# A change to a kernel

A Trainium2 kernel in raw Bass for eight cores. Each change is traced through the code before it is run; then its result is given, and at the end why.

## The inputs

From the reference program:

~~~python
D_MODEL = 1024
BATCH = 32
SEQ = 2048
DEPTH = 1
DEC_BATCH = 32
DEC_SEQ = 64
PAST_LEN = 4096
CHUNK = 64
N_HEADS = 8
HEAD_DIM = 64
ATT_DIM = N_HEADS * HEAD_DIM
BAND_CHUNKS = 8
BAND_PAST = BAND_CHUNKS * CHUNK
MAX_REL = 128
CONV_DIM = 512
CONV_W = 3
D_FF = -(-8 * D_MODEL // (3 * 256)) * 256
IN_DIM = 3 * CONV_DIM + 3 * ATT_DIM + 2 * D_MODEL
RMS_EPS = 1e-6
NEG_INF = -1e30
def setup_inputs(seed: int = 0) -> dict:
    key = jax.random.key(seed)
    ks = jax.random.split(key, 20)
    kv_rows = min(BAND_PAST, PAST_LEN)
    n = jax.random.normal
    f32 = jnp.float32
    return {
        "x_prompt": n(ks[0], (BATCH, SEQ, D_MODEL), f32),
        "x_sample": n(ks[1], (DEC_BATCH, DEC_SEQ, D_MODEL), f32),
        "state_conv": n(ks[2], (DEPTH, DEC_BATCH, CONV_W - 1, CONV_DIM), f32),
        "cache_k": n(ks[3], (DEPTH, DEC_BATCH, kv_rows, N_HEADS, HEAD_DIM), f32),
        "cache_v": n(ks[4], (DEPTH, DEC_BATCH, kv_rows, N_HEADS, HEAD_DIM), f32),
        "g_mix": 1.0 + 0.1 * n(ks[5], (DEPTH, D_MODEL), f32),
        "w_in": n(ks[6], (DEPTH, D_MODEL, IN_DIM), f32) * D_MODEL ** -0.5,
        "w_conv": n(ks[7], (DEPTH, CONV_W, CONV_DIM), f32) * CONV_W ** -0.5,
        "w_conv_out": n(ks[8], (DEPTH, CONV_DIM, D_MODEL), f32) * CONV_DIM ** -0.5,
        "rel_bias": 0.5 * n(ks[9], (DEPTH, N_HEADS, 2 * MAX_REL + 1), f32),
        "w_attn_out": n(ks[10], (DEPTH, ATT_DIM, D_MODEL), f32) * ATT_DIM ** -0.5,
        "w_out": n(ks[11], (DEPTH, D_MODEL, D_MODEL), f32) * D_MODEL ** -0.5,
        "g_ffn": 1.0 + 0.1 * n(ks[12], (DEPTH, D_MODEL), f32),
        "w_ff1": n(ks[13], (DEPTH, D_MODEL, D_FF), f32) * D_MODEL ** -0.5,
        "w_ff3": n(ks[14], (DEPTH, D_MODEL, D_FF), f32) * D_MODEL ** -0.5,
        "w_ff2": n(ks[15], (DEPTH, D_FF, D_MODEL), f32) * D_FF ** -0.5,
        "g_final": 1.0 + 0.1 * n(ks[16], (D_MODEL,), f32),
    }
~~~

## The kernel

This version passes the check below. Parts that the changes do not touch are left out, as marked.

~~~python
import numpy as np
from contextlib import ExitStack
import concourse.bass as bass
import concourse.mybir as mybir
from concourse.bass_utils import run_bass_kernel_spmd
F32 = mybir.dt.float32
BF16 = mybir.dt.bfloat16
AF = mybir.ActivationFunctionType
ALU = mybir.AluOpType
NCORES = 8
D = 1024
DFF = 2816
NH = 8
CD = 512
AD = 512
IN_DIM = 5120
SEQ = 2048
PB = 4
SB = 4
SL = 64
KVR = 512
NS = 4
NSCR = 5
EPS = 1e-6
NEG = -1e30
NT = PB * 4 + 1
LAST = NT - 1
KG = [(0, 8), (8, 8), (16, 6)]
RING = (0, 1, 2)
PAIRS = ((3, 4), (5, 6))
OBANK = 7
FIRST_HALVES = 4
LAST_HALVES = 2
class Tile2:
    def __init__(self, h, width, base=0):
        self.h = h
        self.width = width
        self.base = base
    def ap(self, off, dims, p0=0, pn=128):
        return bass.AP(self.h, p0 * self.width + self.base + off, [[self.width, pn]] + [list(d) for d in dims])
# ... lines 41 to 60 left out
def unit_uses():
    out = [(0, "q"), (0, "k")]
    for t in range(NT):
        for name, *_ in unit_table():
            ahead = name in ("q", "k")
            if not ahead or t + 1 < NT:
                out.append((t + ahead, name))
    return out
def kept_in(ui):
    return (2, 1, 0, 1, 2)[ui % 5]
def is_prompt(t):
    return t < LAST
def stores_kv(t):
    return t == LAST or t % 4 == 3
def subs(t):
    return 4 if t < LAST else 2
def cols(t):
    return 128 * subs(t)
def heads(t):
    return 8 * subs(t)
def first_block(t, i):
    return max(0, 4 - (t % 4) * 4 - i // 8) if is_prompt(t) else 0
def dense_table():
    out = [("conv", 0, 0)]
    for c in range(4):
        out += [("conv", c, 1), ("conv", c + 1, 0) if c < 3 else ("g", 0), ("conv", c, 2)]
    return out + [("g", m) for m in range(1, 16)]
DENSE = dense_table()
HALVES = 2 * len(DENSE) + 8
def halves_by(t, i, part):
    n = heads(t) + 3
    if i < 0:
        return FIRST_HALVES
    return FIRST_HALVES + (HALVES - FIRST_HALVES - LAST_HALVES) * (2 * i + part + 1) // (2 * n)
def dense_between(x0, x1):
    return [DENSE[x // 2] for x in range(x0, min(x1, 2 * len(DENSE))) if x % 2]
def co_between(x0, x1):
    return [x - 2 * len(DENSE) for x in range(max(x0, 2 * len(DENSE)), x1)]
def plan_groups():
    order, bank, before = {}, {}, {}
    holder = [None] * 8
    at = [0]
    count = [0]
    def book(key, banks):
        bank[key] = banks[0]
        before[key] = [holder[b] for b in banks if holder[b] is not None]
        for b in banks:
            holder[b] = key
    def end(key):
        count[0] += 1
        order[key] = count[0]
    def whole(key, ring=range(8)):
        at[0] = (at[0] + 1) % len(ring)
        book(key, (ring[at[0]],))
        end(key)
    def dense(t, x0, x1):
        for x in range(x0, x1):
            if x >= 2 * len(DENSE):
                whole(("co", t, x - 2 * len(DENSE)), RING)
                continue
            kind, *rest = DENSE[x // 2]
            key = (kind, t, *rest)
            if x % 2 == 0:
                at[0] = (at[0] + 1) % 3
                book(key, (RING[at[0]],))
            else:
                end(key)
    def keys(t, part):
        for m in part:
            whole(("k", t, m))
    for sub in range(4):
        whole(("t1", 0, sub))
    for m in range(4):
        whole(("q", 0, m))
    keys(0, range(4))
    for sub in range(4):
        whole(("v", 0, sub))
    for t in range(NT):
        n, ahead = heads(t), t + 1 < NT
        dense(t, 0, FIRST_HALVES)
        for i in range(n + 3):
            if i < n:
                book(("s", t, i), PAIRS[i % 2])
                end(("s", t, i))
            dense(t, halves_by(t, i - 1, 1), halves_by(t, i, 0))
# ... lines 146 to 155 left out
            if i >= 10 and (i - 10) % 8 == 0:
                whole(("ot", t, (i - 10) // 8), RING)
        dense(t, HALVES - LAST_HALVES, HALVES)
        if ahead:
            for sub in range(subs(t + 1)):
                whole(("t1", t + 1, sub))
        for m in range(8):
            whole(("ao", t, m))
        if ahead:
            for m in range(4):
                whole(("q", t + 1, m))
        for sub in range(subs(t)):
            for hf in range(2):
                whole(("wo", t, sub, hf))
            if sub >= 2:
                whole(("t2", t, sub - 2))
        if ahead:
            keys(t + 1, (0, 1))
        whole(("t2", t, subs(t) - 2))
        if ahead:
            keys(t + 1, (2,))
        whole(("t2", t, subs(t) - 1))
        if ahead:
            keys(t + 1, (3,))
            if stores_kv(t + 1):
                for sub in range(subs(t + 1)):
                    whole(("ks", t + 1, sub))
        for i in range(11):
            for jj in range(4):
                whole(("f", t, i, jj))
        for hf in range(2):
            for sub in range(subs(t)):
                book(("f2", t, hf, sub), (hf * 4 + sub,))
                end(("f2", t, hf, sub))
        if ahead:
            for sub in range(subs(t + 1)):
                whole(("v", t + 1, sub))
    return order, bank, before
def plan_scratch():
    slot, before, nth = {}, {}, {}
    holder = [None] * NSCR
    count = [0] * NSCR
    def book(key):
        s = len(slot) % NSCR
        slot[key] = s
        before[key] = holder[s]
        holder[s] = key
        if key[0] in ("ks", "vs"):
            count[s] += 1
            nth[key] = count[s]
    for t in range(NT):
        ahead = t + 1 < NT and stores_kv(t + 1)
        for c in range(4):
            book(("cc", t, c))
# ... lines 210 to 212 left out
        if ahead:
            for sub in range(subs(t + 1)):
                book(("ks", t + 1, sub))
        for c in range(22):
            book(("silu", t, c))
# ... lines 218 to 221 left out
def build_program():
    nc = bass.Bass("TRN2", target_bir_lowering=False)
    def din(name, shape):
        return nc.dram_tensor(name, shape, F32, kind="ExternalInput")
    def dout(name, shape):
        return nc.dram_tensor(name, shape, F32, kind="ExternalOutput")
# ... lines 228 to 247 left out
    ks = dout("ks", [SB, KVR, AD])
    vs = dout("vs", [SB, KVR, AD])
    units = unit_table()
    NU = len(units)
    unit_no = {u[0]: i for i, u in enumerate(units)}
    wsc = nc.dram_tensor("wsc", [NU, 128, 4096], BF16, kind="Internal")
# ... lines 254 to 263 left out
    order, bank, bank_before = plan_groups()
    slot, slot_before, slot_nth = plan_scratch()
    with ExitStack() as es:
        def sbt(name, shape, dtp):
            width = int(np.prod(shape[1:]))
            return Tile2(es.enter_context(nc.sbuf_tensor(name, shape, dtp)), width)
        xbuf = [sbt(f"xbuf{i}", [128, 4, 1024], F32) for i in range(2)]
        xcache = Tile2(xbuf[1].h.bitcast(BF16), 8192)
        xn = [sbt(f"xn{i}", [128, 1024], BF16) for i in range(4)]
        xnT = sbt("xnT", [128, 8, 512], BF16)
        xnT2 = sbt("xnT2", [128, 8, 512], BF16)
        qT = sbt("qT", [128, 4, 512], BF16)
# ... lines 276 to 283 left out
        arena_h = es.enter_context(nc.sbuf_tensor("arena", [128, 8192], F32))
        arena = Tile2(arena_h, 8192)
        arena_bf = Tile2(arena_h.bitcast(BF16), 16384)
        near = sbt("near", [128, NH, 256], F32)
        far = sbt("far", [128, NH], F32)
        cut = sbt("cut", [1, 192], BF16)
        P = [sbt(f"P{i}", [128, 640], BF16) for i in range(2)]
        PT = [sbt(f"PT{i}", [128, 640], BF16) for i in range(2)]
# ... lines 292 to 298 left out
        gfin = sbt("gfin", [128, 1024], F32)
        ident = sbt("ident", [128, 128], BF16)
        gmixc = sbt("gmixc", [128, 8], F32)
        gffnc = sbt("gffnc", [128, 8], F32)
        wcT = sbt("wcT", [128, 3, 4], F32)
        mhalf = sbt("mhalf", [128, 1], F32)
        stats = [[sbt(f"st{n}_{s}", [128, 4], F32) for s in range(4)] for n in range(3)]
        ps_h = es.enter_context(nc.psum_tensor("ps", [128, 4096], F32))
        psf = [Tile2(ps_h, 4096, 512 * i) for i in range(8)]
        psb = [Tile2(ps_h.bitcast(BF16), 8192, 1024 * i) for i in range(8)]
        def sem(name):
            return es.enter_context(nc.semaphore(name))
        group_done = sem("group_done")
        f2_done = sem("f2_done")
        init_done = sem("init_done")
        ident_done = sem("ident_done")
        sq_done, eps_done, rstd_done = sem("sq_done"), sem("eps_done"), sem("rstd_done")
        xn_done, xnT_done = sem("xn_done"), sem("xnT_done")
        q_done, k_done, ks_done, v_done, vs_done = sem("q_done"), sem("k_done"), sem("ks_done"), sem("v_done"), sem("vs_done")
        cc_done, u_done, tap_done, z_done = sem("cc_done"), sem("u_done"), sem("tap_done"), sem("z_done")
        prefix_done = sem("prefix_done")
        vmix_done = sem("vmix_done")
        gate_done = sem("gate_done")
        max_done, p_done = sem("max_done"), sem("p_done")
        near_done, bias_done = sem("near_done"), sem("bias_done")
        pt_dve_done, pt_act_done = sem("pt_dve_done"), sem("pt_act_done")
        rsum_done, o_done, oT_done = sem("rsum_done"), sem("o_done"), sem("oT_done")
        ma_done, mb_done, merged_done = sem("ma_done"), sem("mb_done"), sem("merged_done")
        x1_done, silu_done, h_done, x2_done, y_done = sem("x1_done"), sem("silu_done"), sem("h_done"), sem("x2_done"), sem("y_done")
        keep_sem = [sem(f"wkeep{i}") for i in range(NS)]
        w_sem = [sem(f"wload{i}") for i in range(NS)]
        cast_sem = [sem(f"wcast{i}") for i in range(NS)]
        x_sem = [sem(f"xload{i}") for i in range(8)]
        g_sem, gfin_sem, taps_sem = [sem("gmix"), sem("gffn")], sem("gfin"), sem("taps")
        near_sem, far_sem = sem("bias_near"), sem("bias_far")
        su_sem = [sem(f"sample_u{c}") for c in range(4)]
        cache_sem = [sem(f"cache{i}") for i in range(2)]
        kv_sem = [sem(f"kvstore{i}") for i in range(NSCR)]
        cs_sem = sem("convstore")
        pk_sem = [sem("ksthrough"), sem("vsthrough")]
        y_sem = [sem(f"ystore{i}") for i in range(8)]
        norm_number, xn_number = {}, {}
        for sub in range(4):
# ... lines 342 to 348 left out
        def xn_no(kind, t, sub):
            return xn_number[kind, t, sub]
        def kv_no(t, sub):
            return 4 * ([x for x in range(NT) if stores_kv(x)].index(t)) + sub + 1
        def unit_count(t, i):
            return 32 * t + i + 1
        def two_back(t, i):
            if i >= 2:
                return t, i - 2
            return (t - 1, heads(t - 1) + i - 2) if t else None
        def wait_group(e, kind, key):
            e.wait_ge(group_done, order[(kind,) + tuple(key)])
        def wait_transposed(e, t, i):
            e.wait_ge(pt_act_done if i % 2 else pt_dve_done, 16 * t + i // 2 + 1)
        def wait_evicted(e, key):
            kind, t = key[0], key[1]
            if kind == "t1":
                e.wait_ge(xnT_done, xn_no(0, t, key[2]))
            elif kind == "t2":
                e.wait_ge(xnT_done, xn_no(1, t, key[2]))
            elif kind == "q":
                e.wait_ge(q_done, 4 * t + key[2] + 1)
            elif kind == "k":
                e.wait_ge(k_done, 4 * t + key[2] + 1)
            elif kind == "ks":
                e.wait_ge(ks_done, kv_no(t, key[2]))
            elif kind == "v":
                if stores_kv(t):
                    e.wait_ge(vs_done, kv_no(t, key[2]))
                else:
                    e.wait_ge(v_done, 4 * t + key[2] + 1)
            elif kind == "conv":
                e.wait_ge([cc_done, u_done, z_done][key[3]], 4 * t + key[2] + 1)
            elif kind == "g":
                e.wait_ge(gate_done, 16 * t + key[2] + 1)
            elif kind == "s":
                e.wait_ge(p_done, unit_count(t, key[2]))
            elif kind == "pt":
                wait_transposed(e, t, key[2])
            elif kind == "pv":
                e.wait_ge(o_done, 4 * t + key[2] + 1)
            elif kind == "ot":
# ... lines 391 to 402 left out
        def wait_bank(e, key):
            for old in bank_before[key]:
                wait_evicted(e, old)
        def wait_scratch(e, key):
            old = slot_before[key]
            if old is None:
                return
            kind, t = old[0], old[1]
            if kind in ("ks", "vs"):
                e.wait_ge(kv_sem[slot[old]], 16 * slot_nth[old])
            elif kind == "cc":
                e.wait_ge(u_done, 4 * t + old[2] + 1)
            elif kind == "acc":
                e.wait_ge(z_done, 4 * t + old[2] + 1)
            elif kind == "mb":
                e.wait_ge(merged_done, 8 * t + old[2] + 1)
            elif kind == "silu":
                e.wait_ge(h_done, 22 * t + old[2] + 1)
        def w_ap(t, name, kc, c0, n):
            return wring[use_no[t, name] % NS].ap(kc * units[unit_no[name]][2] + c0, [[1, n]])
        def wait_weights(e, t, name):
            wait_unit_loaded(e, use_no[t, name])
        def wait_unit_loaded(e, n):
            cast, k = arrival[n]
            e.wait_ge(cast_sem[n % NS] if cast else w_sem[n % NS], 16 * k)
        def wait_slot(e, n):
            if n >= NS:
                wait_unit_used(e, n - NS)
                if n - NS in keeping:
                    e.wait_ge(keep_sem[n % NS], 16 * keeping[n - NS])
        def unit_end(t, name):
            if name == "q":
                return ("q", t, 3)
            if name == "k":
                return ("ks", t, subs(t) - 1) if stores_kv(t) else ("k", t, 3)
            if name == "v":
                return ("v", t, subs(t) - 1)
# ... lines 440 to 449 left out
            return ("f2part", t, int(name[3]), int(name[5]))
        def wait_unit_used(e, n):
            end = unit_end(*uses[n])
            if end[0] != "f2part":
                e.wait_ge(group_done, order[end])
            elif end[3] == 2:
                wait_group(e, "f2", (end[1], end[2], subs(end[1]) - 1))
            else:
                e.wait_ge(f2_done, 2 * (2 * end[1] + end[2]) + end[3] + 1)
        def cur_buf(t):
            return t % 2
        def key_tile(t, cur):
            if not is_prompt(t):
                return kTs, 256
            return kT[cur_buf(t) if cur else 1 - cur_buf(t)], 512
        def cache_keys(pair, odd):
            return Tile2(kT[odd].h, 2048) if pair == 0 else Tile2(xcache.h, 8192, 2048 * odd)
        def cache_values(pair, odd):
            return Tile2(va[odd].h, 2048) if pair == 0 else Tile2(xcache.h, 8192, 4096 + 2048 * odd)
        allow = nc.allow_non_contiguous_dma(reason="small one-time / strided loads")
        allow.__enter__()
        def sync_program(e):
            load_x(e, 0)
            e.dma_start(out=gmixc.ap(0, [[1, 8]]), in_=bass.AP(g_mix, 0, [[8, 128], [1, 8]])).then_inc(g_sem[0], 16)
            e.dma_start(out=wcT.ap(0, [[1, 12]]), in_=bass.AP(w_conv, 0, [[12, 128], [1, 12]])).then_inc(taps_sem, 16)
            e.dma_start(out=near.ap(0, [[1, 2048]]), in_=bass.AP(bias_near, 0, [[2048, 128], [1, 2048]])).then_inc(near_sem, 16)
            e.dma_start(out=far.ap(0, [[1, 8]]), in_=bass.AP(bias_far, 0, [[8, 128], [1, 8]])).then_inc(far_sem, 16)
            e.dma_start(out=gffnc.ap(0, [[1, 8]]), in_=bass.AP(g_ffn, 0, [[8, 128], [1, 8]])).then_inc(g_sem[1], 16)
            e.dma_start(out=gfin.ap(0, [[1, 1024]]), in_=bass.AP(g_fin, 0, [[0, 128], [1, 1024]])).then_inc(gfin_sem, 16)
            for n, (t, name) in enumerate(uses):
                if name == "g1" and t + 1 < NT:
# ... lines 481 to 487 left out
        def load_prefixes(e):
            e.wait_ge(z_done, 4 * LAST)
            e.wait_ge(cs_sem, 16 * 16)
            for c in range(4):
                e.dma_start(out=ubuf[c].ap(0, [[66, SB], [1, 2]]),
                            in_=bass.AP(sconv, c * 1024, [[8, 128], [2, SB], [1, 2]])).then_inc(su_sem[c], 16)
        def load_x(e, t):
            p = t % 2
            for sub in range(subs(t)):
                if t >= 2:
                    e.wait_ge(y_sem[4 * p + sub], 16 * ((t - 2) // 2 + 1))
                if is_prompt(t):
                    src = bass.AP(xp, ((t // 4) * SEQ + (t % 4) * 512 + sub * 128) * D, [[D, 128], [1, D]])
                else:
                    src = bass.AP(xs, sub * 128 * D, [[D, 128], [1, D]])
                e.dma_start(out=xbuf[p].ap(sub * 1024, [[1, 1024]]), in_=src).then_inc(x_sem[4 * p + sub], 16)
        def unit_place(n):
            ui = unit_no[uses[n][1]]
            return ui, units[ui][1] * units[ui][2]
        def keep_weights(e, n):
            ui, sz = unit_place(n)
            wait_unit_loaded(e, n)
            e.dma_start(out=bass.AP(wsc, ui * 128 * 4096, [[4096, 128], [1, sz]]),
                        in_=wring[n % NS].ap(0, [[1, sz]])).then_inc(keep_sem[n % NS], 16)
        def load_weights(e, n):
            ui, sz = unit_place(n)
            wait_slot(e, n)
            e.wait_ge(keep_sem[kept_at[ui] % NS], 16 * keeping[kept_at[ui]])
            e.dma_start(out=wring[n % NS].ap(0, [[1, sz]]),
                        in_=bass.AP(wsc, ui * 128 * 4096, [[4096, 128], [1, sz]])).then_inc(w_sem[n % NS], 16)
        def pool_rstd(e, kind, t):
            for sub in range(subs(t)):
                st, k = stats[kind][sub], norm_number[kind, t, sub]
                e.wait_ge(sq_done, k)
                e.tensor_scalar(out=st.ap(1, [[1, 1]]), in0=st.ap(0, [[1, 1]]), scalar1=EPS, scalar2=None,
                                op0=ALU.add).then_inc(eps_done, 1)
                e.wait_ge(eps_done, k)
                e.tensor_tensor(out=st.ap(2, [[1, 1]]), in0=st.ap(1, [[1, 1]]), in1=mhalf.ap(0, [[1, 1]]),
                                op=ALU.pow).then_inc(rstd_done, 1)
        def pool_cast(e, n0, n1):
            for n in range(n0, n1):
                if not arrival[n][0]:
                    continue
                ui, sz = unit_place(n)
                wait_slot(e, n)
                e.dma_start(out=wring[n % NS].ap(0, [[1, sz]]),
                            in_=bass.AP(wu, ui * 128 * 4096, [[4096, 128], [1, sz]])).then_inc(cast_sem[n % NS], 16)
        def pool_cache(e, pair):
            e.dma_start(out=vmix.ap(pair * 512, [[1, 512]], p0=0, pn=64),
                        in_=bass.AP(cv, ((2 * pair + 1) * KVR + KVR - SL) * AD, [[AD, 64], [1, AD]])).then_inc(cache_sem[pair], 16)
            for odd in range(2):
                src = (2 * pair + odd) * 128 * 2048
                e.dma_start(out=cache_keys(pair, odd).ap(0, [[1, 2048]]),
                            in_=bass.AP(ckT, src, [[2048, 128], [1, 2048]])).then_inc(cache_sem[pair], 16)
                e.dma_start(out=cache_values(pair, odd).ap(0, [[1, 2048]]),
                            in_=bass.AP(cvr, src, [[2048, 128], [1, 2048]])).then_inc(cache_sem[pair], 16)
# ... lines 544 to 609 left out
        def pe_transposes(e, kind, t, sub):
            key = (("t1", "t2")[kind], t, sub)
            b = bank[key]
            e.wait_ge(xn_done, xn_no(kind, t, sub))
            wait_bank(e, key)
            for kc in range(8):
                ins = e.transpose(out=psb[b].ap(kc * 128, [[1, 128]]), in_=xn[sub].ap(kc * 128, [[1, 128]]),
                                  identity=ident.ap(0, [[1, 128]]))
            ins.then_inc(group_done, 1)
        def pe_feature_group(e, key, t, name, c0, rhs, nk):
            b = bank[key]
            wait_bank(e, key)
            for kc in range(nk):
                ins = e.matmul(psf[b].ap(0, [[1, cols(t)]]), lhsT=w_ap(t, name, kc, c0, 128),
                               rhs=rhs.ap(kc * 512, [[1, cols(t)]]), start=(kc == 0), stop=(kc == nk - 1))
            ins.then_inc(group_done, 1)
        def pe_token_group(e, key, t, name, sub, lhs):
            b = bank[key]
            wait_bank(e, key)
            for kc in range(8):
                ins = e.matmul(psf[b].ap(0, [[1, 512]]), lhsT=lhs.ap(kc * 512 + sub * 128, [[1, 128]]),
                               rhs=w_ap(t, name, kc, 0, 512), start=(kc == 0), stop=(kc == 7))
            ins.then_inc(group_done, 1)
        def pe_dense(e, t, x0, x1):
            for x in range(x0, x1):
# ... lines 635 to 651 left out
                if x % 2:
                    ins.then_inc(group_done, 1)
        def pe_cut(e, out):
            e.matmul(out, lhsT=cut.ap(0, [[1, 128]], pn=1), rhs=cut.ap(128, [[1, 64]], pn=1), start=False, stop=True,
                     skip_group_check=True)
        def pe_scores(e, t, i):
# ... lines 658 to 664 left out
            if is_prompt(t):
# ... lines 666 to 672 left out
                e.matmul(psf[b + 1].ap(0, [[1, n]]), lhsT=q, rhs=own.ap(hc * stride, [[1, n]], p0=hp, pn=64),
                         start=True, stop=True).then_inc(group_done, 1)
            else:
                q_even = qT.ap(hc * 512 + sub * 128, [[1, 64]], p0=hp, pn=64)
# ... lines 677 to 682 left out
                e.matmul(psf[b].ap(64, [[1, 448]], p0=64, pn=64), lhsT=q_odd,
                         rhs=odd.ap(hc * 512, [[1, 448]], p0=hp, pn=64), start=True, stop=True)
                e.matmul(psf[b + 1].ap(0, [[1, 128]], p0=0, pn=64), lhsT=q_even,
                         rhs=own.ap(hc * stride + 128 * sub, [[1, 128]], p0=hp, pn=64), start=True, stop=True)
                e.matmul(psf[b + 1].ap(0, [[1, 64]], p0=64, pn=64), lhsT=q_odd,
                         rhs=odd.ap(hc * 512 + 448, [[1, 64]], p0=hp, pn=64), start=True, stop=True)
                e.matmul(psf[b + 1].ap(64, [[1, 64]], p0=64, pn=64), lhsT=q_odd,
                         rhs=own.ap(hc * stride + 128 * sub + 64, [[1, 64]], p0=hp, pn=64),
                         start=True, stop=True).then_inc(group_done, 1)
        def pe_transpose_p(e, t, i):
            key = ("pt", t, i)
            e.wait_ge(p_done, unit_count(t, i))
            for j in range(first_block(t, i), 5):
                ins = e.transpose(out=psb[bank[key]].ap(j * 128, [[1, 128]]), in_=P[i % 2].ap(j * 128, [[1, 128]]),
                                  identity=ident.ap(0, [[1, 128]]))
            ins.then_inc(group_done, 1)
        def pe_values(e, t, i):
            sub, h = i // 8, i % 8
# ... lines 701 to 704 left out
            if is_prompt(t):
                for j in range(first_block(t, i), 5):
                    v = va[cur_buf(t)] if j >= 4 - sub else va[1 - cur_buf(t)]
                    ins = e.matmul(psf[OBANK].ap(h * 64, [[1, 64]]), lhsT=pt.ap(j * 128, [[1, 128]]),
                                   rhs=v.ap((sub + j) % 4 * 512 + h * 64, [[1, 64]]),
                                   start=(j == first_block(t, i)), stop=(j == 4), skip_group_check=True)
            else:
                even, odd = cache_values(sub, 0), cache_values(sub, 1)
                for j in range(5):
                    v = even.ap(j * 512 + h * 64, [[1, 64]]) if j < 4 else vas.ap(sub * 512 + h * 64, [[1, 64]])
                    e.matmul(psf[OBANK].ap(h * 64, [[1, 64]], p0=0, pn=64), lhsT=pt.ap(j * 128, [[1, 64]]), rhs=v,
                             start=(j == 0), stop=(j == 4), skip_group_check=True)
                out = psf[OBANK].ap(h * 64, [[1, 64]], p0=64, pn=64)
                for j in range(5):
                    v = odd.ap(j * 512 + h * 64, [[1, 64]]) if j < 4 else vmix.ap(sub * 512 + h * 64, [[1, 64]])
                    ins = e.matmul(out, lhsT=pt.ap(j * 128 + 64, [[1, 64]]), rhs=v, start=(j == 0), stop=(j == 4),
                                   skip_group_check=True)
            ins.then_inc(group_done, 1)
        def pe_out_transposes(e, t, sub):
            key = ("ot", t, sub)
            e.wait_ge(o_done, 4 * t + sub + 1)
            wait_bank(e, key)
            for hc in range(4):
                ins = e.transpose(out=psb[bank[key]].ap(hc * 128, [[1, 128]]), in_=osb[sub % 2].ap(hc * 128, [[1, 128]]),
                                  identity=ident.ap(0, [[1, 128]]))
            ins.then_inc(group_done, 1)
        def pe_keys(e, t, part):
            for m in part:
                pe_feature_group(e, ("k", t, m), t, "k", m * 128, xnT, 8)
        def tensor_program(e):
            e.wait_ge(ident_done, 1)
            e.wait_ge(init_done, 6)
            for sub in range(4):
                pe_transposes(e, 0, 0, sub)
            e.wait_ge(xnT_done, xn_no(0, 0, 3))
            wait_weights(e, 0, "q")
            for m in range(4):
                pe_feature_group(e, ("q", 0, m), 0, "q", m * 128, xnT, 8)
            wait_weights(e, 0, "k")
            pe_keys(e, 0, range(4))
            wait_weights(e, 0, "v")
            for sub in range(4):
                pe_token_group(e, ("v", 0, sub), 0, "v", sub, xnT)
            for t in range(NT):
                n, ahead = heads(t), t + 1 < NT
                pe_dense(e, t, 0, FIRST_HALVES)
                e.wait_ge(q_done, 4 * t + 4)
                e.wait_ge(k_done, 4 * t + 4)
                for i in range(n + 3):
                    if i < n:
# ... lines 755 to 761 left out
                    if i == 2:
                        e.wait_ge(v_done, 4 * t + subs(t))
                        if not is_prompt(t):
                            e.wait_ge(vmix_done, 2)
# ... lines 766 to 775 left out
                for m in range(8):
                    pe_feature_group(e, ("ao", t, m), t, "ao", m * 128, oT, 4)
                if ahead:
                    wait_weights(e, t + 1, "q")
                    e.wait_ge(xnT_done, xn_no(0, t + 1, subs(t + 1) - 1))
                    for m in range(4):
                        pe_feature_group(e, ("q", t + 1, m), t + 1, "q", m * 128, xnT, 8)
                wait_weights(e, t, "wo0")
                wait_weights(e, t, "wo1")
                e.wait_ge(merged_done, 8 * t + 8)
                for sub in range(subs(t)):
                    for hf in range(2):
                        pe_token_group(e, ("wo", t, sub, hf), t, f"wo{hf}", sub, merged)
                    if sub >= 2:
                        pe_transposes(e, 1, t, sub - 2)
                if ahead:
                    wait_weights(e, t + 1, "k")
                    pe_keys(e, t + 1, (0, 1))
                pe_transposes(e, 1, t, subs(t) - 2)
                if ahead:
                    pe_keys(e, t + 1, (2,))
                pe_transposes(e, 1, t, subs(t) - 1)
                if ahead:
                    pe_keys(e, t + 1, (3,))
                    if stores_kv(t + 1):
                        for sub in range(subs(t + 1)):
                            pe_token_group(e, ("ks", t + 1, sub), t + 1, "k", sub, xnT)
                e.wait_ge(xnT_done, xn_no(1, t, subs(t) - 1))
                for i in range(11):
                    wait_weights(e, t, f"ff{i}")
                    for jj in range(4):
                        pe_feature_group(e, ("f", t, i, jj), t, f"ff{i}", jj * 128, xnT2, 8)
                e.wait_ge(h_done, 22 * t + 22)
                for hf in range(2):
                    for kg, (k0, nk) in enumerate(KG):
                        wait_weights(e, t, f"w2_{hf}_{kg}")
                        for sub in range(subs(t)):
                            key = ("f2", t, hf, sub)
                            if kg == 0:
                                wait_bank(e, key)
                            for kc in range(nk):
                                ins = e.matmul(psf[bank[key]].ap(0, [[1, 512]]),
                                               lhsT=arena_bf.ap((k0 + kc) * 512 + sub * 128, [[1, 128]]),
                                               rhs=w_ap(t, f"w2_{hf}_{kg}", kc, 0, 512),
                                               start=(kg == 0 and kc == 0), stop=(kg == 2 and kc == nk - 1))
                            if kg == 2:
                                ins.then_inc(group_done, 1)
                        if kg < 2:
                            ins.then_inc(f2_done, 1)
                if ahead:
                    wait_weights(e, t + 1, "v")
                    for sub in range(subs(t + 1)):
                        pe_token_group(e, ("v", t + 1, sub), t + 1, "v", sub, xnT)
        def act_square(e, kind, t, sub):
            if kind == 1 and t + 1 < NT and sub < subs(t + 1):
                wait_group(e, "t1", (t + 1, sub))
            elif kind == 0 and t > 1:
                wait_group(e, "t2", (t - 2, sub))
            e.activation(out=xn[sub].ap(0, [[1, 1024]]), in_=xbuf[t % 2].ap(sub * 1024, [[1, 1024]]), func=AF.Square,
                         scale=1.0 / 32, accum_out=stats[kind][sub].ap(0, [[1, 1]])).then_inc(sq_done, 1)
        def act_scale(e, kind, t, sub):
            e.wait_ge(rstd_done, norm_number[kind, t, sub])
            e.activation(out=xn[sub].ap(0, [[1, 1024]]), in_=xbuf[t % 2].ap(sub * 1024, [[1, 1024]]), func=AF.Copy,
                         scale=stats[kind][sub].ap(2, [[1, 1]])).then_inc(xn_done, 1)
        def act_evictions(e, t, x0, x1):
            for kind, *rest in dense_between(x0, x1):
                if kind == "conv" and rest[1] == 0:
# ... lines 843 to 845 left out
                    wait_group(e, "conv", (t, c, 0))
                    e.activation(out=scr[slot[key]].ap(0, [[1, cols(t)]]),
                                 in_=psf[bank["conv", t, c, 0]].ap(0, [[1, cols(t)]]), func=AF.Copy).then_inc(cc_done, 1)
                if kind == "g":
                    m = rest[0]
                    wait_group(e, "g", (t, m))
                    e.activation(out=arena.ap(m * 512, [[1, cols(t)]]), in_=psf[bank["g", t, m]].ap(0, [[1, cols(t)]]),
                                 func=AF.Tanh, scale=0.5).then_inc(gate_done, 1)
        def act_exp(e, t, i):
# ... lines 855 to 866 left out
        def act_transposed(e, t, i):
            n0 = 128 * first_block(t, i)
            if two_back(t, i):
                wait_group(e, "pvh", two_back(t, i))
            wait_group(e, "pt", (t, i))
            e.activation(out=PT[i % 2].ap(n0, [[1, 640 - n0]]), in_=psb[bank["pt", t, i]].ap(n0, [[1, 640 - n0]]),
                         func=AF.Copy).then_inc(pt_act_done, 1)
        def act_out(e, t, sub):
            wait_group(e, "ot", (t, sub))
            e.activation(out=oT.ap(sub * 128, [[512, 4], [1, 128]]),
                         in_=psb[bank["ot", t, sub]].ap(0, [[128, 4], [1, 128]]), func=AF.Copy).then_inc(oT_done, 1)
        def act_queries(e, t):
            for m in range(4):
                wait_group(e, "q", (t, m))
                e.activation(out=qT.ap(m * 512, [[1, cols(t)]]), in_=psf[bank["q", t, m]].ap(0, [[1, cols(t)]]),
                             func=AF.Copy, scale=0.125).then_inc(q_done, 1)
        def store_kv(e, t, sub, key, dst_p, dst_s):
            i, n = slot[key], slot_nth[key]
            if n > 1:
                e.wait_ge(kv_sem[i], 16 * (n - 1))
            if is_prompt(t):
                e.dma_start(out=bass.AP(dst_p, ((t // 4) * KVR + sub * 128) * AD, [[AD, 128], [1, AD]]),
                            in_=scr[i].ap(0, [[1, 512]])).then_inc(kv_sem[i], 16)
            else:
                e.dma_start(out=bass.AP(dst_s, (2 * sub * KVR + KVR - SL) * AD, [[KVR * AD, 2], [AD, 64], [1, AD]]),
                            in_=scr[i].ap(0, [[1, 512]])).then_inc(kv_sem[i], 16)
        def act_norm_ahead(e, t, i):
            S = subs(t + 1)
# ... lines 895 to 905 left out
        def scalar_program(e):
# ... lines 907 to 912 left out
            for t in range(NT):
                ahead = t + 1 < NT
                if 2 <= t < 2 + 2 * SB:
                    s = (t - 2) // 2
                    dst, src, done = ((ks, ck, pk_sem[0]), (vs, cv, pk_sem[1]))[t % 2]
                    if s:
                        e.wait_ge(done, 16 * s)
# ... lines 920 to 922 left out
                act_evictions(e, t, 0, FIRST_HALVES)
                if stores_kv(t):
                    for sub in range(subs(t)):
                        e.wait_ge(vs_done, kv_no(t, sub))
                        store_kv(e, t, sub, ("vs", t, sub), vp, vs)
                for i in range(n + 3):
# ... lines 929 to 935 left out
                    if ahead:
                        act_norm_ahead(e, t, i)
                act_evictions(e, t, halves_by(t, n + 2, 0), HALVES)
                act_out(e, t, subs(t) - 1)
                if ahead:
                    act_queries(e, t + 1)
                for sub in range(subs(t)):
                    e.wait_ge(x1_done, 8 * t + 2 * sub + 2)
                    act_square(e, 1, t, sub)
                    act_scale(e, 1, t, sub)
                if ahead and stores_kv(t + 1):
                    for sub in range(subs(t + 1)):
                        key = ("ks", t + 1, sub)
                        wait_scratch(e, key)
                        wait_group(e, "ks", (t + 1, sub))
                        e.activation(out=scr[slot[key]].ap(0, [[1, 512]]), in_=psf[bank[key]].ap(0, [[1, 512]]),
                                     func=AF.Copy).then_inc(ks_done, 1)
                    for sub in range(subs(t + 1)):
                        e.wait_ge(ks_done, kv_no(t + 1, sub))
                        store_kv(e, t + 1, sub, ("ks", t + 1, sub), kp, ks)
                for i in range(11):
                    for cc in range(2):
                        key = ("silu", t, 2 * i + cc)
                        wait_scratch(e, key)
                        wait_group(e, "f", (t, i, cc))
                        e.activation(out=scr[slot[key]].ap(0, [[1, cols(t)]]),
                                     in_=psf[bank["f", t, i, cc]].ap(0, [[1, cols(t)]]), func=AF.Silu).then_inc(silu_done, 1)
                for sub in range(subs(t)):
                    e.wait_ge(x2_done, 8 * t + subs(t) + sub + 1)
                    act_square(e, 2, t, sub)
        def dve_xnT(e, kind, t, sub):
            key = (("t1", "t2")[kind], t, sub)
            g = gffnc if kind else gmixc
            e.wait_ge(group_done, order[key])
            e.tensor_tensor(out=(xnT2 if kind else xnT).ap(sub * 128, [[512, 8], [1, 128]]), in0=psb[bank[key]].ap(0, [[128, 8], [1, 128]]),
                            in1=g.ap(0, [[1, 8], [0, 128]]), op=ALU.mult).then_inc(xnT_done, 1)
        def dve_max(e, t, i):
# ... lines 973 to 983 left out
            e.tensor_reduce(out=negmax[i % 2].ap(0, [[1, 1]]), in_=psf[bank["s", t, i]].ap(s0 + 128 * j0, [[1, 640 - 128 * j0]]),
                            axis=mybir.AxisListType.X, op=ALU.max, negate=True).then_inc(max_done, 1)
        def dve_transposed(e, t, i):
            n0 = 128 * first_block(t, i)
            if two_back(t, i):
                wait_group(e, "pvh", two_back(t, i))
            wait_group(e, "pt", (t, i))
            e.tensor_copy(out=PT[i % 2].ap(n0, [[1, 640 - n0]]),
                          in_=psb[bank["pt", t, i]].ap(n0, [[1, 640 - n0]])).then_inc(pt_dve_done, 1)
        def dve_normalize(e, t, sub):
            e.wait_ge(p_done, unit_count(t, 8 * sub + 7))
            if 4 * t + sub >= 1:
                e.wait_ge(o_done, 4 * t + sub)
            e.reciprocal(out=rsum.ap(0, [[1, 8]]), in_=sums[sub % 2].ap(0, [[1, 8]])).then_inc(rsum_done, 1)
            if 4 * t + sub >= 2:
                wait_group(e, "ot", (t, sub - 2) if sub >= 2 else (t - 1, sub + 2))
            wait_group(e, "pv", (t, sub))
            e.wait_ge(rsum_done, 4 * t + sub + 1)
            e.tensor_tensor(out=osb[sub % 2].ap(0, [[64, 8], [1, 64]]), in0=psf[OBANK].ap(0, [[64, 8], [1, 64]]),
                            in1=rsum.ap(0, [[1, 8], [0, 64]]), op=ALU.mult).then_inc(o_done, 1)
        def dve_conv_step(e, t, c, step):
# ... lines 1005 to 1036 left out
            else:
                e.wait_ge(tap_done, 3 * k)
                wait_group(e, "conv", (t, c, 2))
                e.tensor_tensor(out=zT.ap(c * 512, [[1, cols(t)]]), in0=psf[bank["conv", t, c, 2]].ap(0, [[1, cols(t)]]),
                                in1=sa.ap(0, [[1, cols(t)]]), op=ALU.mult).then_inc(z_done, 1)
        def dve_conv(e, t, at, x, most):
            done = dense_between(0, x)
            while most and at < 20 and ("conv", at // 5, 2 if at % 5 == 4 else 1) in done:
                dve_conv_step(e, t, at // 5, at % 5)
                at, most = at + 1, most - 1
            return at
        def dve_gate_a(e, t, x0, x1):
            for m in co_between(x0, x1):
                a = arena.ap(m * 512, [[1, cols(t)]])
                e.wait_ge(gate_done, 16 * t + 16)
                wait_group(e, "co", (t, m))
                e.scalar_tensor_tensor(out=a, in0=a, scalar=1.0, in1=psf[bank["co", t, m]].ap(0, [[1, cols(t)]]),
                                       op0=ALU.add, op1=ALU.mult).then_inc(ma_done, 1)
        def dve_keys(e, t, part):
            own, stride = key_tile(t, True)
            for m in part:
                wait_group(e, "k", (t, m))
                e.tensor_copy(out=own.ap(m * stride, [[1, cols(t)]]),
                              in_=psf[bank["k", t, m]].ap(0, [[1, cols(t)]])).then_inc(k_done, 1)
        def dve_values(e, t, sub):
            v = va[cur_buf(t)] if is_prompt(t) else vas
            b = bank["v", t, sub]
            wait_group(e, "v", (t, sub))
            if not is_prompt(t):
                e.tensor_copy(out=vmix.ap(sub * 512, [[1, 512]], p0=64, pn=64),
                              in_=psf[b].ap(0, [[1, 512]], p0=64, pn=64)).then_inc(vmix_done, 1)
            e.tensor_copy(out=v.ap(sub * 512, [[1, 512]]), in_=psf[b].ap(0, [[1, 512]])).then_inc(v_done, 1)
            if stores_kv(t):
                key = ("vs", t, sub)
                wait_scratch(e, key)
                e.tensor_copy(out=scr[slot[key]].ap(0, [[1, 512]]), in_=psf[b].ap(0, [[1, 512]])).then_inc(vs_done, 1)
        def dve_final(e, t, sub):
            x = xbuf[t % 2].ap(sub * 1024, [[1, 1024]])
            e.wait_ge(rstd_done, norm_number[2, t, sub])
            e.scalar_tensor_tensor(out=x, in0=x, scalar=stats[2][sub].ap(2, [[1, 1]]),
                                   in1=gfin.ap(0, [[1, 1024]]), op0=ALU.mult, op1=ALU.mult).then_inc(y_done, 1)
        def vector_program(e):
            e.wait_ge(init_done, 2)
            e.tensor_copy(out=ident.ap(0, [[1, 128]]), in_=scr[0].ap(0, [[1, 128]])).then_inc(ident_done, 1)
            e.wait_ge(g_sem[0], 16)
            for sub in range(4):
# ... lines 1083 to 1091 left out
            e.wait_ge(near_done, 8)
            dve_keys(e, 0, range(4))
            for sub in range(4):
                dve_values(e, 0, sub)
            for t in range(NT):
# ... lines 1097 to 1113 left out
                for m in range(8):
# ... lines 1115 to 1117 left out
                    wait_group(e, "ao", (t, m))
                    e.scalar_tensor_tensor(out=sb.ap(0, [[1, cols(t)]]), in0=arena.ap(4096 + m * 512, [[1, cols(t)]]), scalar=1.0,
                                           in1=psf[bank["ao", t, m]].ap(0, [[1, cols(t)]]),
                                           op0=ALU.add, op1=ALU.mult).then_inc(mb_done, 1)
                    e.wait_ge(ma_done, 8 * t + m + 1)
                    e.wait_ge(mb_done, 8 * t + m + 1)
                    e.tensor_tensor(out=merged.ap(m * 512, [[1, cols(t)]]), in0=arena.ap(m * 512, [[1, cols(t)]]),
                                    in1=sb.ap(0, [[1, cols(t)]]), op=ALU.add).then_inc(merged_done, 1)
                for sub in range(subs(t)):
                    for hf in range(2):
                        x = xbuf[t % 2].ap(sub * 1024 + hf * 512, [[1, 512]])
                        wait_group(e, "wo", (t, sub, hf))
                        e.scalar_tensor_tensor(out=x, in0=psf[bank["wo", t, sub, hf]].ap(0, [[1, 512]]), scalar=0.5, in1=x,
                                               op0=ALU.mult, op1=ALU.add).then_inc(x1_done, 1)
                    if sub >= 2:
                        dve_xnT(e, 1, t, sub - 2)
                if ahead:
                    dve_keys(e, t + 1, (0, 1))
                dve_xnT(e, 1, t, subs(t) - 2)
                if ahead:
                    dve_keys(e, t + 1, (2,))
                dve_xnT(e, 1, t, subs(t) - 1)
                if ahead:
                    dve_keys(e, t + 1, (3,))
                for i in range(11):
                    for cc in range(2):
                        c = 2 * i + cc
                        key = ("f", t, i, 2 + cc)
                        e.wait_ge(silu_done, 22 * t + c + 1)
                        e.wait_ge(group_done, order[key])
                        e.tensor_tensor(out=arena_bf.ap(c * 512, [[1, cols(t)]]), in0=psf[bank[key]].ap(0, [[1, cols(t)]]),
                                        in1=scr[slot["silu", t, c]].ap(0, [[1, cols(t)]]), op=ALU.mult).then_inc(h_done, 1)
                for hf in range(2):
                    for sub in range(subs(t)):
                        x = xbuf[t % 2].ap(sub * 1024 + hf * 512, [[1, 512]])
                        wait_group(e, "f2", (t, hf, sub))
                        e.tensor_tensor(out=x, in0=psf[bank["f2", t, hf, sub]].ap(0, [[1, 512]]), in1=x,
                                        op=ALU.add).then_inc(x2_done, 1)
                if ahead:
# ... lines 1157 to 1163 left out
            def _(e):
                sync_program(e)
            @block.gpsimd
            def _(e):
                pool_program(e)
            @block.scalar
            def _(e):
                scalar_program(e)
            @block.vector
            def _(e):
                vector_program(e)
            @block.tensor
            def _(e):
                tensor_program(e)
        allow.__exit__(None, None, None)
    return nc
_NC_CACHE = {}
# ... lines 1181 to 1232 left out
~~~

## The check

Each version is built for the chip and then run in the instruction-level simulator with its race detector on. The run must end, and the outputs must be finite and agree with the reference within bounds. A version can fail by a data race, a semaphore race, a deadlock, NaN or inf, wrong values, a read of memory that it has not written, or a refusal by the build. The simulator fills memory that was never written with NaN and refuses most reads of bytes that still belong to an earlier tile. The race detector takes semaphore waits and drains, with what follows from them, as order. Queue order serves between TensorE's matmuls and transposes, except in the row-tile case below; on another engine it does not order a compute instruction's write after an earlier compute instruction's read, whatever the distance. It also counts as data races, when nothing orders them, two engines on one PSUM bank and 32-partition quadrant, reads included; two matmuls from different row tiles of one tiling mode into one bank and quadrant; and two Pool instructions in which different Q7 cores both read or both write the same 16 partitions, the cores being counted from each operand's start partition. A wait on an engine's compute instruction covers its earlier compute instructions. Most reads of SBUF or PSUM bytes last written under another tensor's name are refused, padding included.

## Change 1, to the kernel above

~~~diff
--- before.py
+++ after.py
@@ -96,6 +96,10 @@
     return [DENSE[x // 2] for x in range(x0, min(x1, 2 * len(DENSE))) if x % 2]
 def co_between(x0, x1):
     return [x - 2 * len(DENSE) for x in range(max(x0, 2 * len(DENSE)), x1)]
+def key_parts(t):
+    if subs(t) == 2:
+        return (0,), (1,), ()
+    return (0, 1), (2,), (3,)
 def plan_groups():
     order, bank, before = {}, {}, {}
     holder = [None] * 8
@@ -127,7 +131,7 @@
                 end(key)
     def keys(t, part):
         for m in part:
-            whole(("k", t, m))
+            whole(("ks" if stores_kv(t) else "k", t, m))
     for sub in range(4):
         whole(("t1", 0, sub))
     for m in range(4):
@@ -170,16 +174,16 @@
             if sub >= 2:
                 whole(("t2", t, sub - 2))
         if ahead:
-            keys(t + 1, (0, 1))
+            keys(t + 1, key_parts(t + 1)[0])
         whole(("t2", t, subs(t) - 2))
         if ahead:
-            keys(t + 1, (2,))
+            keys(t + 1, key_parts(t + 1)[1])
         whole(("t2", t, subs(t) - 1))
         if ahead:
-            keys(t + 1, (3,))
+            keys(t + 1, key_parts(t + 1)[2])
             if stores_kv(t + 1):
-                for sub in range(subs(t + 1)):
-                    whole(("ks", t + 1, sub))
+                for m in range(4):
+                    whole(("k", t + 1, m))
         for i in range(11):
             for jj in range(4):
                 whole(("f", t, i, jj))
@@ -314,7 +318,7 @@
         ident_done = sem("ident_done")
         sq_done, eps_done, rstd_done = sem("sq_done"), sem("eps_done"), sem("rstd_done")
         xn_done, xnT_done = sem("xn_done"), sem("xnT_done")
-        q_done, k_done, ks_done, v_done, vs_done = sem("q_done"), sem("k_done"), sem("ks_done"), sem("v_done"), sem("vs_done")
+        q_done, k_done, ks_done, kb_done, v_done, vs_done = sem("q_done"), sem("k_done"), sem("ks_done"), sem("kb_done"), sem("v_done"), sem("vs_done")
         cc_done, u_done, tap_done, z_done = sem("cc_done"), sem("u_done"), sem("tap_done"), sem("z_done")
         prefix_done = sem("prefix_done")
         vmix_done = sem("vmix_done")
@@ -372,6 +376,7 @@
                 e.wait_ge(k_done, 4 * t + key[2] + 1)
             elif kind == "ks":
                 e.wait_ge(ks_done, kv_no(t, key[2]))
+                e.wait_ge(kb_done, kv_no(t, key[2]))
             elif kind == "v":
                 if stores_kv(t):
                     e.wait_ge(vs_done, kv_no(t, key[2]))
@@ -462,6 +467,8 @@
             if not is_prompt(t):
                 return kTs, 256
             return kT[cur_buf(t) if cur else 1 - cur_buf(t)], 512
+        def key_rows(sub, c0, n):
+            return arena_bf.ap(22 * 512 + sub * 512 + c0, [[1, n]])
         def cache_keys(pair, odd):
             return Tile2(kT[odd].h, 2048) if pair == 0 else Tile2(xcache.h, 8192, 2048 * odd)
         def cache_values(pair, odd):
@@ -730,7 +737,19 @@
             ins.then_inc(group_done, 1)
         def pe_keys(e, t, part):
             for m in part:
-                pe_feature_group(e, ("k", t, m), t, "k", m * 128, xnT, 8)
+                if stores_kv(t):
+                    pe_token_group(e, ("ks", t, m), t, "k", m, xnT)
+                else:
+                    pe_feature_group(e, ("k", t, m), t, "k", m * 128, xnT, 8)
+        def pe_key_transposes(e, t):
+            e.wait_ge(kb_done, kv_no(t, subs(t) - 1))
+            for m in range(4):
+                key = ("k", t, m)
+                wait_bank(e, key)
+                for sub in range(subs(t)):
+                    ins = e.transpose(out=psb[bank[key]].ap(sub * 128, [[1, 128]]), in_=key_rows(sub, m * 128, 128),
+                                      identity=ident.ap(0, [[1, 128]]))
+                ins.then_inc(group_done, 1)
         def tensor_program(e):
             e.wait_ge(ident_done, 1)
             e.wait_ge(init_done, 6)
@@ -790,16 +809,15 @@
                         pe_transposes(e, 1, t, sub - 2)
                 if ahead:
                     wait_weights(e, t + 1, "k")
-                    pe_keys(e, t + 1, (0, 1))
+                    pe_keys(e, t + 1, key_parts(t + 1)[0])
                 pe_transposes(e, 1, t, subs(t) - 2)
                 if ahead:
-                    pe_keys(e, t + 1, (2,))
+                    pe_keys(e, t + 1, key_parts(t + 1)[1])
                 pe_transposes(e, 1, t, subs(t) - 1)
                 if ahead:
-                    pe_keys(e, t + 1, (3,))
+                    pe_keys(e, t + 1, key_parts(t + 1)[2])
                     if stores_kv(t + 1):
-                        for sub in range(subs(t + 1)):
-                            pe_token_group(e, ("ks", t + 1, sub), t + 1, "k", sub, xnT)
+                        pe_key_transposes(e, t + 1)
                 e.wait_ge(xnT_done, xn_no(1, t, subs(t) - 1))
                 for i in range(11):
                     wait_weights(e, t, f"ff{i}")
@@ -1052,7 +1070,20 @@
                 wait_group(e, "co", (t, m))
                 e.scalar_tensor_tensor(out=a, in0=a, scalar=1.0, in1=psf[bank["co", t, m]].ap(0, [[1, cols(t)]]),
                                        op0=ALU.add, op1=ALU.mult).then_inc(ma_done, 1)
+        def dve_key_rows(e, t, part):
+            for sub in part:
+                wait_group(e, "ks", (t, sub))
+                e.tensor_copy(out=key_rows(sub, 0, 512), in_=psf[bank["ks", t, sub]].ap(0, [[1, 512]])).then_inc(kb_done, 1)
+        def dve_keys_turned(e, t):
+            own, stride = key_tile(t, True)
+            for m in range(4):
+                wait_group(e, "k", (t, m))
+                e.tensor_copy(out=own.ap(m * stride, [[1, cols(t)]]),
+                              in_=psb[bank["k", t, m]].ap(0, [[1, cols(t)]])).then_inc(k_done, 1)
         def dve_keys(e, t, part):
+            if stores_kv(t):
+                dve_key_rows(e, t, part)
+                return
             own, stride = key_tile(t, True)
             for m in part:
                 wait_group(e, "k", (t, m))
@@ -1132,13 +1163,15 @@
                     if sub >= 2:
                         dve_xnT(e, 1, t, sub - 2)
                 if ahead:
-                    dve_keys(e, t + 1, (0, 1))
+                    dve_keys(e, t + 1, key_parts(t + 1)[0])
                 dve_xnT(e, 1, t, subs(t) - 2)
                 if ahead:
-                    dve_keys(e, t + 1, (2,))
+                    dve_keys(e, t + 1, key_parts(t + 1)[1])
                 dve_xnT(e, 1, t, subs(t) - 1)
                 if ahead:
-                    dve_keys(e, t + 1, (3,))
+                    dve_keys(e, t + 1, key_parts(t + 1)[2])
+                    if stores_kv(t + 1):
+                        dve_keys_turned(e, t + 1)
                 for i in range(11):
                     for cc in range(2):
                         c = 2 * i + cc
~~~

### Trace

1. The diff, hunk by hunk.
 - `key_parts(t)`: new helper. Two-sub tiles give (0,),(1,),(); others give (0,1),(2,),(3,).
 - `plan_groups`, `keys`: key is "ks" for tiles that store, else "k".
 - `plan_groups`, end of tile: parts come from `key_parts`; after them four ("k", t+1, m) groups replace the ("ks", ...) groups.
 - `kb_done`: new semaphore.
 - `wait_evicted`: "ks" now also waits `kb_done`.
 - `key_rows`: a view of `arena_bf` at 11264 + sub*512.
 - `pe_keys`: token groups for storing tiles; new `pe_key_transposes` writes bf16 banks of "k".
 - `tensor_program`: parts, then the transposes.
 - `dve_key_rows`, `dve_keys_turned`, `dve_keys`: VectorE evicts "ks" to the arena and "k" to `kT`/`kTs`.
 - `vector_program`: parts, then `dve_keys_turned`.
 The ScalarE program is not in the diff.

2. Group order, plan against PE. Storing tiles are 3, 7, 11, 15 and 16. For t+1 = 3 the plan gives ks0, ks1, t2(2), ks2, t2(3), ks3, k0..k3, then f. PE issues `pe_keys` (0,1), the t2 transposes, (2,), t2, (3,), then `pe_key_transposes` over m = 0..3: the same order. For t+1 = 16 it is ks0, t2, ks1, t2, nothing, k0..k3, on both sides. Tile 0 does not store, so its startup path keeps "k" feature groups. The counts agree.

3. Semaphore counts. `kv_no(3, 0..3)` = 1..4, `kv_no(7, ·)` = 5..8, `kv_no(15, 3)` = 16, `kv_no(16, 0..1)` = 17, 18. `dve_key_rows` increments `kb_done` once per sub, so 4 per prompt tile and 2 for tile 16. `e.wait_ge(kb_done, kv_no(t, subs(t) - 1))` asks 4, 8, 12, 16, 18. `k_done` still gets four per tile, so 4*t + m + 1 holds. Only VectorE increments either.

4. Weights. Is "k" released too early? `unit_end` returns ("ks", t, subs(t) - 1) for storing tiles, and ks3 (ks1 for tile 16) is now the last matmul that reads them; the transposes read `key_rows` and `ident`. The wait still covers every use.

5. The arena range. `key_rows` spans bf16 columns 11264..13311, fp32 columns 5632..6655, which are gates m = 11 and 12. The h values end at 22*512 = 11264, so f2 operands do not overlap. Gates 11 and 12 of tile t are last read in the `mb` step (m = 3, 4 there). VectorE queue order alone does not protect a write after that read. `merged_done` follows `wait_ge(mb_done, ...)`, PE waits `merged_done, 8 * t + 8` before wo, and `dve_key_rows` waits the later ks group. That chain closes it.

6. The next writer of the range is ACT's Tanh for tile t+1, gates 11 and 12. `wait_group(e, "g", (t, m))` names a group issued after the key transposes on PE, and matmuls complete in program order (the Trainium skill, "TensorE: Matmul & The Clock Gate"). PE's reads of `key_rows` precede the increment. PE's first read follows `kb_done`, so the bytes are written, through the same `arena_bf` view.

7. Operands and values. The transpose takes bf16 [128 tokens, 128 features] against a bf16 identity and writes a bf16 128-column run at sub*128, an even-length aligned run. Block m holds features m*128.., tokens sub*128.., which is what the feature group held. `dve_keys_turned` copies cols(t) = 512 or 256 columns from `psb`, exactly those written. Keys were rounded to bf16 on reaching `kT` before too.

8. Does PE wait in a circle? k0 waits `kb_done` for all subs; VectorE reaches row 3 after the t2 evictions, and those need ACT's `act_scale`, which ACT runs before its ks copies. ACT's ks copies need only the ks groups and scratch. The bank of a ks group is reused eight groups later: from ks3 that is f(0, 3), after ACT and VectorE can have moved on. No cycle shows.

9. Who reads the ks bank? On VectorE: `wait_group(e, "ks", (t, sub))` then `e.tensor_copy(out=key_rows(sub, 0, 512), in_=psf[bank["ks", t, sub]].ap(0, [[1, 512]])).then_inc(kb_done, 1)`. On ScalarE, unchanged: `wait_scratch(e, key)`, `wait_group(e, "ks", (t + 1, sub))`, then an activation with `in_=psf[bank[key]]`, incrementing `ks_done`. Both read all 128 partitions of one bank. Before the change only ScalarE read it.

10. Is ScalarE's read ordered after VectorE's? For t = 2, sub 0, both wait for the same group value, which PE raises before either read. ScalarE's loop has no wait on `kb_done`. `wait_scratch` can wait `kv_sem`, `u_done`, `z_done`, `merged_done` or `h_done`; the entries planned before ks are tile t's conv and merge scratch or older ones, all finished before the ks group. The preceding `x1_done` wait (8*t + 8) names VectorE additions that come before `dve_key_rows`. Nothing covers the copy.

11. The reverse: is VectorE's read of ks0 after ScalarE's? `dve_key_rows` waits only the group, and nothing on its way waits `ks_done`. `store_kv` and the `ks_done` waits are on ScalarE after its own reads. The new line in `wait_evicted`, waiting both semaphores, protects PE's next write to the bank, not the two readers from each other. The pair remains unordered for ks0 of tile 3, and likewise later. The Trainium skill, "PSUM — Partial Sum Buffer", states that ScalarE-read with VectorE-read on one bank and quadrant raises a collision, and the check counts reads.

12. Weighing. Parts of the ScalarE and VectorE programs are left out, but the ks loop, `wait_scratch` and `dve_key_rows` are printed. Counts, arena reuse, weights and transposes hold up. The two unordered readers of each ks bank stand on every schedule, first met at tile 3, prepared in the t = 2 trip. The forecast is a data race on a PSUM bank between ScalarE's copy to scratch and VectorE's copy to `key_rows`.

Verdict before the run: it fails with a data race (chance of passing: 4 in 100).

### Result

The version failed with a data race.

~~~text
PsumBankConflict: PSUM bank conflict (core 0): Activation READ(ps) and the earlier DVE READ(ps) both use PSUM bank 3, partitions 0-31, and nothing orders them: the earlier instruction is DVE instruction #560 and engine Activation is only synchronized with DVE instructions through #558.
Prior Instruction I-9897 : DVE TensorCopy out=[dt.bfloat16@arena_set+11264:[[16384, 128], [1, 512]]] in=[dt.float32@ps_set+1536:[[4096, 128], [1, 512]]]  update:S[kb_done]++1
Current Instruction I-3829 : ACT Activation out=[dt.float32@scr2_set:[[512, 128], [1, 512]]] in=[dt.float32@ps_set+1536:[[4096, 128], [1, 512]], 0, 1, 0] func=ActivationFunctionType.Copy  update:S[ks_done]++1
~~~

## Trying a fix

Steps 9 to 11 found it: PSUM bank 3 is the "ks" bank, DVE #560 the `kb_done` copy into `arena`+11264, Activation the `ks_done` copy into `scr2`. Activation knows DVE only through #558. ScalarE must wait for the matching `kb_done`; VectorE already reaches its copy independently of ScalarE's.

~~~diff
--- before.py
+++ after.py
@@ -967,4 +967,5 @@
                         wait_scratch(e, key)
                         wait_group(e, "ks", (t + 1, sub))
+                        e.wait_ge(kb_done, kv_no(t + 1, sub))
                         e.activation(out=scr[slot[key]].ap(0, [[1, 512]]), in_=psf[bank[key]].ap(0, [[1, 512]]),
                                      func=AF.Copy).then_inc(ks_done, 1)
~~~

Each ScalarE read now follows VectorE's read of the same bank, for counts 1 to 18. The new risk is a circle, but VectorE's rows need only `act_scale` results, which ScalarE issues before this loop, and "ks" groups. PE's k2 then waits for both readers of ks0, and neither needs k2. The remaining risk lies in left-out waits that name "k" or "ks" groups. Chance of passing: 88 in 100.

The patched version passed the check.

The run confirms the added order in the simulator; the patched version was not run on a chip. The patch cures the fault and gives up the overlap of the two reads. The rule asks only that one read follow the other, so the "must" above is too strict: it names one of the two possible directions. The forecast's "need only" is too narrow: `wait_group(e, "wo", (t, sub, hf))` and the "t2" groups also precede VectorE's rows. Its k2 holds for prompt tiles; for tile 16, f(0, 0) reuses ks0's bank. Neither closes a circle.

## Why change 1 failed

The deciding rule is the check's: two engines on one PSUM bank and quadrant need an order between them, reads included. Before the change ScalarE was the sole reader of a "ks" group, so its group wait sufficed. The Trainium skill's PSUM page reports mostly wrong data for such colliding reads, so on a chip the copied keys would be at risk whenever the two copies overlap.

The trace in hindsight. Steps 9 to 11 decided it, and they hold. The recount of the rest agrees: `kb_done` targets 4, 8, 12, 16, 18; gates 11 and 12 at fp32 columns 5632 to 6655; f(0, 3) eight groups after ks3. The patched version keeps the transposes, arena rows and group order, which settles the doubts of steps 2 to 8 for the simulator only. Step 7's earlier bf16 rounding in `kT` and step 10's list of scratch entries before ks rest partly on left-out lines.

To carry over. When a change gives a PSUM bank a second reader on another engine, look for an order between the two reads wherever they share a quadrant, by one wait or a chain of waits; a wait by the bank's next writer on both does not order them.
